# A change to a kernel

A Trainium2 kernel in raw Bass. Each change is traced through the code before it is run; then its result is given, and at the end why.

## The inputs

From the reference program:

~~~python
D_MODEL = 1024
BATCH = 1
SEQ = 512
DEPTH = 2
DEC_BATCH = 8
DEC_SEQ = 4
PAST_LEN = 2048
PAGE_SIZE = 128
N_EVEN = (DEPTH + 1) // 2
N_ODD = DEPTH // 2
CONV_K = 3
EPS = 1e-6
A_WIDTH = D_MODEL // 2
B_HEADS = 8
B_KV_HEADS = 2
B_GROUP = B_HEADS // B_KV_HEADS
B_HEAD_DIM = (D_MODEL // 2) // B_HEADS
WINDOW = 128
AB_SPLITS = [A_WIDTH, 2 * A_WIDTH, 3 * A_WIDTH, 3 * A_WIDTH + B_HEADS * B_HEAD_DIM,
             3 * A_WIDTH + (B_HEADS + B_KV_HEADS) * B_HEAD_DIM]
D_IN_AB = 3 * A_WIDTH + (B_HEADS + 2 * B_KV_HEADS) * B_HEAD_DIM
D_MIX_AB = A_WIDTH + B_HEADS * B_HEAD_DIM
C_HEADS = 8
C_DK = 128
C_DV = D_MODEL // C_HEADS
C_DK_T = C_HEADS * C_DK
C_DV_T = C_HEADS * C_DV
D_IN_C = 2 * C_DK_T + 2 * C_DV_T
HGRN_CHUNK = 64
D_FF = ((8 * D_MODEL // 3 + 255) // 256) * 256
kernel_name = 'hybrid_shortconv_swa_hgrn2_convffn_step'
_drawn_inputs = setup_inputs
def setup_inputs(seed: int = 0) -> dict:
    key = jax.random.key(seed)
    ks = jax.random.split(key, 24)
    f32 = jnp.float32
    def nrm(k, shape, scale=1.0):
        return scale * jax.random.normal(k, shape, f32)
    win_buf = min(WINDOW, PAST_LEN)
    return {
        'x_prompt': nrm(ks[0], (BATCH, SEQ, D_MODEL)),
        'x_sample': nrm(ks[1], (DEC_BATCH, DEC_SEQ, D_MODEL)),
        'state_conv_a': nrm(ks[2], (N_EVEN, DEC_BATCH, CONV_K - 1, A_WIDTH)),
        'cache_swa_k': nrm(ks[3], (N_EVEN, DEC_BATCH, win_buf, B_KV_HEADS, B_HEAD_DIM)),
        'cache_swa_v': nrm(ks[4], (N_EVEN, DEC_BATCH, win_buf, B_KV_HEADS, B_HEAD_DIM)),
        'state_hgrn': nrm(ks[5], (N_ODD, DEC_BATCH, C_HEADS, C_DK, C_DV), 0.3),
        'state_ffn_conv': nrm(ks[6], (DEPTH, DEC_BATCH, CONV_K - 1, D_FF), 0.5),
        'norm_mix_pre': 1.0 + nrm(ks[7], (DEPTH, D_MODEL), 0.02),
        'norm_mix_post': 1.0 + nrm(ks[8], (DEPTH, D_MODEL), 0.02),
        'norm_ffn_pre': 1.0 + nrm(ks[9], (DEPTH, D_MODEL), 0.02),
        'norm_ffn_post': 1.0 + nrm(ks[10], (DEPTH, D_MODEL), 0.02),
        'w_in_ab': nrm(ks[11], (N_EVEN, D_MODEL, D_IN_AB), D_MODEL ** -0.5),
        'conv_a_w': nrm(ks[12], (N_EVEN, CONV_K, A_WIDTH), CONV_K ** -0.5),
        'attn_sinks': nrm(ks[13], (N_EVEN, B_HEADS)),
        'w_out_ab': nrm(ks[14], (N_EVEN, D_MIX_AB, D_MODEL), D_MIX_AB ** -0.5),
        'w_in_c': nrm(ks[15], (N_ODD, D_MODEL, D_IN_C), D_MODEL ** -0.5),
        'hgrn_lb_logits': nrm(ks[16], (DEPTH, C_DK_T)),
        'hgrn_norm_g': 1.0 + nrm(ks[17], (N_ODD, C_DV), 0.02),
        'w_out_c': nrm(ks[18], (N_ODD, C_DV_T, D_MODEL), C_DV_T ** -0.5),
        'w_ffn_up': nrm(ks[19], (DEPTH, D_MODEL, 2 * D_FF), D_MODEL ** -0.5),
        'ffn_conv_w': nrm(ks[20], (DEPTH, CONV_K, D_FF), CONV_K ** -0.5),
        'w_ffn_down': nrm(ks[21], (DEPTH, D_FF, D_MODEL), D_FF ** -0.5),
    }
def setup_inputs(seed=0):
    import zlib
    import numpy as np
    out = dict(_drawn_inputs(seed))
    spreads = {}
    factors = {'norm_ffn_post': 2.914, 'hgrn_norm_g': 5.283}
    for name, (base, spread) in spreads.items():
        noise = np.random.default_rng([zlib.crc32(name.encode()), seed]).standard_normal(out[name].shape)
        drawn = base * np.exp(spread * noise) if base else spread * noise
        out[name] = __import__('jax').numpy.asarray(drawn.astype(out[name].dtype))
    for name, factor in factors.items():
        out[name] = (out[name] * factor).astype(out[name].dtype)
    return out
~~~

## The kernel

This version passes the check below. Parts that the changes do not touch are left out, as marked.

~~~python
from contextlib import ExitStack
import numpy as np
import concourse.bass as bass
from concourse import mybir
F32 = mybir.dt.float32
F32R = mybir.dt.float32r
I32 = mybir.dt.int32
ALU = mybir.AluOpType
ACT = mybir.ActivationFunctionType
AX_X = mybir.AxisListType.X
P = 128
D = 1024
TP, NB, TS = 512, 8, 4
# ... lines 14 to 27 left out
NCH = TP // CH
# ... lines 29 to 32 left out
PHASES = [("in_ab", 18, 8), ("out_ab", 8, 8), ("up0", 2 * KF, 8), ("down0", 2 * KD, KFH),
# ... lines 34 to 52 left out
def half_of(m):
    n, h = divmod(m, 2)
    kt = [k for name, u, k in PHASES if UNIT0[name] <= n < UNIT0[name] + u][0]
    first = (kt + 1) // 2
    return n, h, (0, first)[h], (first, kt - first)[h]
# ... lines 58 to 105 left out
def build(nc, dram):
# ... lines 107 to 113 left out
    with ctx:
        x = sb("x", [P, KD, T])
        rstd = sb("rstd", [P, T])
        S = [sb(f"scratch{i}", [P, T]) for i in range(4)]
# ... lines 118 to 134 left out
        with ExitStack() as at:
# ... lines 136 to 143 left out
            with ExitStack() as a:
# ... lines 145 to 170 left out
                with ExitStack() as b:
# ... lines 172 to 181 left out
                    kt = sb("kt", [P, NCH, P], F32, b)
                    kt_s = sb("kt_s", [3 * NB * TS, P], F32R, b)
# ... lines 184 to 195 left out
        A = [bank(f"aux{i}") for i in range(4)]
# ... lines 197 to 239 left out
        names = ("fl_ready", "sig_ready", "ff_ready", "lf_ready", "G_ready", "eG_ready", "qG_ready",
                 "kd_diff", "kd_exp", "kd_ready", "lev_diff", "lev_exp", "lev_ready", "diag_diff", "diag_exp",
                 "diag_ready", "al_done", "al_taken", "al_copied", "u_done", "us_done", "st_ready", "oc_done",
                 "osq_ready", "ostat_done", "ors_ready", "og_ready", "oy_ready", "oy_hi", "oy_lo",
                 "kdT_done", "kdT_hi", "kdT_copied", "v_hi", "v_lo", "vcT_done", "vcT_copied", "vbd_ready", "gn_ready",
                 "sg_ready", "gs_ready", "s0_scaled", "snew_ready", "lb_ready", "lb_done")
        C = {n: sem(n) for n in names}
# ... lines 247 to 260 left out
        R0, R1, R2 = [slice(i * NB * TS, (i + 1) * NB * TS) for i in range(3)]
# ... lines 262 to 317 left out
        def _(pe):
            def half(m, off, out, moving, kt_base, start, stop, tile_waits=None, ks=None, signal=1, ts=(0, 1), done=None):
                n, half_, _, kts = half_of(m + off if isinstance(off, int) else m)
                slot = slot_of(n) if isinstance(off, int) else n % 2
                if ks is None or 0 in ks:
                    pe.wait_ge(lo_ready, m + 1 + off)
                for k in ks or range(kts):
                    wc = slice(half_at(slot, half_) + k * P, half_at(slot, half_) + (k + 1) * P)
                    kk_ = kt_base + k
                    if tile_waits is not None:
# ... lines 328 to 335 left out
                if done is not None:
# ... lines 337 to 533 left out
                            half(2 * (UNIT0[name] + u) + e, 8 * i, u % 2, h, 4 * e, e == 0, e == 1)
                first_pair(name, norm)
                third_unit(name, norm // 2)
                half(2 * (UNIT0[name] + 2) + 1, 0, 0, h, 4, False, True)
                up(0, (3,))
                with pe.Fori(1, KF // 2) as i:
                    up(i, range(4))
                name = f"down{layer}"
                def down(i, peeled_first):
                    for tile in range(2):
                        pe.wait_ge(evac, TILE0[name] + tile - 1 + 2 * i)
                        if isinstance(i, int) and i == KD // 2 - 1 and tile == 1:
                            n = UNIT0[name] + 2 * KD - 2
                            last_tile([n, n + 1], (g_hi, g_lo), norm + 1)
                            continue
                        for r in range(2):
                            if peeled_first and tile == 0:
                                pe.wait_ge(g_ready, CA + KF * layer + (KFH, KF)[r])
                            for e in range(2):
                                half(2 * (UNIT0[name] + 2 * tile + r) + e, 8 * i, tile, (g_hi, g_lo),
                                     KFH * r + 6 * e, r == 0 and e == 0, r == 1 and e == 1)
                down(0, True)
                with pe.Fori(1, KD // 2 - 1) as i:
                    down(i, False)
                down(KD // 2 - 1, False)
                if layer == 1:
                    stats(norm + 1, 1)
            ffn(0)
            def levels(hd, which):
                b = (1, 2, 3, 0, 1)[which]
                lhs, rhs = (E2, E1) if which == 0 else (lev[which - 1], lev[which - 1])
                for c in range(NCH):
                    cs = slice(c * CH, (c + 1) * CH)
                    if which == 1:
                        mm = pe.matmul(A[b][64 * (c % 2):64 * (c % 2) + 64, 64 * (c // 2):64 * (c // 2) + 64],
                                       lhs[:, c * CH:c * CH + 64], lhs[:, c * CH + 64:(c + 1) * CH], start=True, stop=True)
                    elif which == 2:
                        for n in range(2):
                            at, col = 32 * (2 * n + c % 2), c * CH + 64 * n
                            mm = pe.matmul(A[b][at:at + 32, 32 * (c // 2):32 * (c // 2) + 32], lhs[:, col:col + 32],
                                           lhs[:, col + 32:col + 64], start=True, stop=True)
                    else:
                        for n in range(4):
                            rows, block = slice(32 * n, 32 * n + 32), slice(c * CH + 32 * n, c * CH + 32 * n + 32)
                            out, moving = A[b][rows, block], rhs[:, block]
                            if which:
                                out = A[b][rows, c * 64 + 16 * n:c * 64 + 16 * n + 16]
                                moving = later(moving, SPANS[which - 1])
                            mm = pe.matmul(out, lhs[:, block], moving, start=True, stop=True)
                mm.then_inc(C["al_done"], 1)
            def hgrn_tick(t, prev, cur):
                if prev is not None:
                    if t == 0:
                        pe.wait_ge(C["diag_ready"], 2 * prev + 2)
                        pe.wait_ge(C["kdT_copied"], prev + 1)
                        levels(prev, 0)
                        pe.wait_ge(C["v_hi"], prev + 1)
                        pe.matmul(A[3][0:NB * TS, 0:NB * TS], E2[:, TP:T], E1[:, TP:T], start=True, stop=True
                                  ).then_inc(C["al_done"], 1)
# ... lines 593 to 607 stand in the diff
                        pe.wait_ge(C["vbd_ready"], prev + 1)
                        for z in range(2):
                            pe.matmul(A[z][:, :], kt_s[:], vbd[:, 4 * z:4 * z + 4, :], start=True, stop=True
                                      ).then_inc(C["us_done"], 1)
                        pe.wait_ge(C["qG_ready"], prev + 1)
                        pe.wait_ge(state0_in, 16 * prev + 16)
                        for c in range(NCH):
                            cs = slice(c * CH, (c + 1) * CH)
                            mm = pe.matmul(A[3][:, cs], vt[:, c, :], AT[:, cs], start=True, stop=c == 0)
                            if c:
                                mm = pe.matmul(A[3][:, cs], Sst[:, c - 1, :], qG[:, cs], start=False, stop=True)
                        pe.matmul(A[2][:, 0:NB * TS], vt_s[:], AT_s[:], start=True, stop=False,
                                  skip_group_check=True)
                        for b in range(NB):
                            for i in range(4):
                                rows = slice(32 * i, 32 * i + 32)
                                mm = pe.matmul(A[2][rows, b * TS:(b + 1) * TS], S0[:, b, rows],
                                               qG[:, TP + b * TS:TP + (b + 1) * TS],
                                               start=False, stop=True, skip_group_check=True)
                        mm.then_inc(C["oc_done"], 1)
                    if t == 4:
                        pe.wait_ge(C["snew_ready"], 2 * prev + 2)
                        pe.wait_ge(C["osq_ready"], prev + 1)
                        pe.matmul(A[0][:, 0:H], ones[:], S[2][:, 0:H], start=True, stop=True)
# ... lines 632 to 638 stand in the diff
                        for c in range(NCH):
                            pe.transpose(A[0][:, c * P:(c + 1) * P], kd[:, c * CH:(c + 1) * CH], ident[:])
                        pe.transpose(A[1][0:NB * TS, 0:P], kd[:, TP:T], ident[:]).then_inc(C["kdT_done"], 1)
                    if t == 6:
                        pe.wait_ge(evac, tile("in_c", 2) + 4 * cur)
                        if prev is not None:
                            pe.wait_ge(C["og_ready"], prev + 1)
                        for c in range(NCH):
                            pe.transpose(A[3][:, c * P:(c + 1) * P], vv[:, c * CH:(c + 1) * CH], ident[:])
                        pe.transpose(A[2][0:NB * TS, 0:P], vv[:, TP:T], ident[:]).then_inc(C["vcT_done"], 1)
            def head(hd, prev, units):
                for u in units:
                    pe.wait_ge(evac, TILE0["in_c"] + u - 1 + 4 * hd)
                    for e in range(2):
                        if prev is None and (u, e) == (2, 0):
                            third_unit("in_c", 2)
                        else:
                            half(2 * (UNIT0["in_c"] + u) + e, 8 * hd, u % 2, h, 4 * e, e == 0, e == 1)
                        hgrn_tick(2 * u + e, prev, hd)
            first_pair("in_c", 4)
            head(0, None, (2, 3))
            with pe.Fori(1, HEADS) as hd:
                head(hd, hd - 1, range(4))
            def yc_ready(k):
                return (C["oy_lo"], k + 1)
            m = 2 * UNIT0["out_c"]
            for u in range(2):
                pe.wait_ge(evac, TILE0["out_c"] + u - 1)
                for e in range(2):
                    for t in ((0,), (1, 2), (3,), (4,))[2 * u + e]:
                        hgrn_tick(t, HEADS - 1, None)
                    half(m + 2 * u + e, 0, u, (y_hi, y_lo), 4 * e, e == 0, False, yc_ready if u == 0 else None,
                         ks=range(4 - e), signal=int(m + 2 * u + e == m))
            for u in range(2):
                half(m + 2 * u + 1, 0, u, (y_hi, y_lo), 4, False, True, yc_ready if u == 0 else None,
                     ks=[3], signal=1 + u)
            out_phase("out_c", (y_hi, y_lo), 5, None, first=2)
            ffn(1)
        @block.scalar
        def _(act):
            step = Steps(act_step)
            def split(m, off):
                s = m + off if isinstance(off, int) else m
                if s >= 2 * UNITS:
                    return
                n, h_, kt0, kts = half_of(s)
                if h_ == 0:
                    act.wait_ge(raw_ready[n % 4], 16 * ((m // 2) // 4 + 1) + (off * 2))
                slot = n % 2
                if isinstance(off, int):
                    slot = slot_of(n)
                    slot_free(n, h_, s)
                else:
                    act.wait_ge(half_done, m - 3 + off)
                cols, to = slice(kt0 * P, (kt0 + kts) * P), half_at(slot, h_)
                act.copy(w_hi[slot][:, to:to + kts * P], raw[n % 4][:, cols]).then_inc(hi_ready, 1)
            def slot_free(n, h_, s):
                for out, up in (("out_ab", "up0"), ("out_c", "up1")):
                    u = n - UNIT0[out]
# ... lines 698 to 723 left out
            def norm_root(norm, out, t):
# ... lines 725 to 727 left out
                step.mark(act.activation(out[:, cols(t)], src, ACT.Ln, bias=eps[:], scale=1.0 / (32 * D if pre else D)))
                step.wait(act)
                act.activation(out[:, cols(t)], out[:, cols(t)], ACT.Exp, scale=-0.5).then_inc(rstd_ready, 1)
            def sums_out(pre, t):
                act.wait_ge(sq_summed, 2 * pre - 1 + t)
                act.copy(S[2][:, cols(t)], A[2 + t][:, 0:H]).then_inc(sums_taken, 1)
# ... lines 734 to 762 left out
            def probs_copied(s):
                act.wait_ge(pT_done, s + 2)
                if s < 0:
                    act.copy(pT_s[:].rearrange("p a b -> p (a b)"), A[2][:, 0:2 * P]).then_inc(pT_copied, 1)
                    act.copy(pT_n[:].rearrange("p a b -> p (a b)"), A[3][0:TS, 0:2 * P]).then_inc(pT_copied, 1)
# ... lines 768 to 770 left out
                if s < 2:
                    act.copy(pT[:, 1, :], A[3][:]).then_inc(pT_copied, 2)
                    return
                for c in range(2):
                    act.copy(pT[:, c, :], A[2 + c][:]).then_inc(pT_copied, 1)
# ... lines 776 to 782 left out
            def attention_hi(s):
                act.wait_ge(o_done, s + 2)
                if s < 0:
                    for g in range(2):
# ... lines 787 to 789 left out
                        i_ = act.copy(dst, src.rearrange("p b (j t) -> p b j t", j=GRP))
# ... lines 791 to 793 left out
                act.copy(y_hi[:, 2 * pair:2 * pair + 2, n * WIN:(n + 1) * WIN],
# ... lines 795 to 802 left out
            def vT(part):
                act.wait_ge(vT_done, part + 1)
                if part == 0:
                    act.copy(vtok[:].rearrange("p a b -> p (a b)"), A[2][:]).then_inc(vT_copied, 1)
                else:
                    b = slice(4 * part - 4, 4 * part)
                    act.copy(vnew[:, b, :].rearrange("p a b -> p (a b)"), A[4 - part][0:TS, :]).then_inc(vT_copied, 1)
            for m in range(1, 36):
# ... lines 811 to 824 left out
                if m >= 12 and r == 5:
                    act.wait_ge(evac, tile("in_ab", 8 + 3 * c))
                    act.copy(y_hi[:, GRP + c, :], S[0][:]).then_inc(g_hi_ready, 1)
# ... lines 828 to 929 left out
            def ffn(layer):
                name = f"up{layer}"
                def up(i, s_off, first=False):
                    for u in range(2):
                        pair = CA + KF * layer + u + 2 * i
                        for t in range(4):
# ... lines 936 to 950 left out
                            if t == 3:
                                if first and u == 0:
                                    act.wait_ge(rescaled, RESCALED[name] + 2)
                                else:
                                    act.wait_ge(evac, tile(name, 2 * u + 1) + 4 * i)
                                act.copy(g_hi[:, u + 2 * i, :], S[3][:]).then_inc(g_hi_ready, 1)
                up(0, 0, True)
                act.preload_act_table_set("gelu_apprx_tanh_and_others")
                with act.Fori(1, KF // 2 - 1) as i:
                    up(i, 0)
                up(KF // 2 - 1, 8 * (KF // 2 - 1))
                name = f"down{layer}"
                def down(i, s_off):
                    for e in range(2):
                        if e == 1 and s_off > 0:
                            continue
                        for t in range(4):
                            split(2 * UNIT0[name] + 4 * e + t + 4 + s_off, 8 * i if s_off == 0 else 0)
                        if True:
                            out_tile(tile(name, e) + 2 * i, 3 + 4 * layer, 2 * i + e, e)
                with act.Fori(0, KD // 2 - 1) as i:
                    down(i, 0)
                act.preload_act_table_set("natural_log_exp_and_others")
                down(KD // 2 - 1, 8 * (KD // 2 - 1))
                if layer == 0:
                    after_down(3, gain_col(MIX_PRE, 1), "in_c")
                else:
                    after_down(7)
            ffn(0)
            STEPS_C = 7
            def hgrn_tick(t, prev, cur):
                if prev is not None:
                    if t == 0:
                        act.wait_ge(C["gn_ready"], prev + 1)
                        step.mark(act.activation(sg[:], sg[:], ACT.Exp, scale=-1.0))
                        step.wait(act)
                        step.mark(act.activation(sg[:], sg[:], ACT.Ln, bias=1.0))
                        step.wait(act)
                        act.activation(sg[:], sg[:], ACT.Exp, scale=-1.0).then_inc(C["sg_ready"], 1)
                    if t == 3:
                        act.wait_ge(C["oc_done"], prev + 1)
                        act.activation(S[2][:, 0:TP], A[3][:], ACT.Square)
                        act.activation(S[2][:, TP:T], A[2][:, 0:NB * TS], ACT.Square).then_inc(C["osq_ready"], 1)
                        if cur is not None:
                            act.wait_ge(C["s0_scaled"], prev + 1)
                            act.dma_start(S0[:], dram["state0"][cur, :, :, :]).then_inc(state0_in, 16)
                    if t == 4:
                        act.wait_ge(C["ostat_done"], prev + 1)
                        for z in range(2):
                            step.mark(act.activation(S[3][:, z * H:(z + 1) * H], A[z][:, 0:H], ACT.Ln, bias=eps[:],
                                                       scale=1.0 / P))
                        step.wait(act)
                        act.activation(S[3][:], S[3][:], ACT.Exp, scale=-0.5).then_inc(C["ors_ready"], 1)
                        act.wait_ge(C["snew_ready"], 2 * prev + 2)
                        act.dma_start(dram["o_ss"][prev, :, :, :], Snew[:]).then_inc(state_out, 16)
                        act.dma_start(dram["o_sp"][prev, :, :], Sst[:, NCH - 1, :]).then_inc(state_out, 16)
                if cur is not None:
                    if t == 1:
                        act.wait_ge(C["fl_ready"], cur + 1)
                        step.mark(act.activation(S[0][:], S[0][:], ACT.Exp, scale=-1.0))
                        step.wait(act)
# ... lines 1012 to 1018 stand in the diff
                    act.wait_ge(C["al_done"], 6 * prev + 3)
                    for z in range(2):
                        act.copy(pairs[0:64, z, :, 64:128], wide_[64 * z:64 * z + 64])
                    act.wait_ge(C["al_done"], 6 * prev + 4)
                    for n in range(2):
                        for z in range(2):
                            i_ = act.copy(pairs[64 * n:64 * n + 32, z, :, 64 * n + 32:64 * n + 64],
# ... lines 1026 to 1044 stand in the diff
                if cur is not None:
                    if t == 4:
                        act.wait_ge(C["diag_diff"], cur + 1)
                        act.activation(E1[:], E2[:], ACT.Exp)
                        act.activation(E2[:], E2[:], ACT.Exp, scale=-1.0).then_inc(C["diag_exp"], 1)
                    if 4 <= t <= 7:
                        l = t - 4
                        act.wait_ge(C["lev_diff"], 4 * cur + l + 1)
                        v = lev[l][:].rearrange("p (n a s) -> p n a s", a=2, s=SPANS[l])
                        act.activation(v[:, :, 0, :], v[:, :, 0, :], ACT.Exp, scale=-1.0)
                        act.activation(v[:, :, 1, :], v[:, :, 1, :], ACT.Exp).then_inc(C["lev_exp"], 1)
                    if t == 7:
                        act.wait_ge(state0_in, 16 * cur + 16)
                        act.wait_ge(C["eG_ready"], cur + 1)
                        if prev is not None:
                            act.wait_ge(state_out, 32 * prev + 32)
                        for b in range(NB):
                            last = TP + (b + 1) * TS - 1
# ... lines 1063 to 1068 stand in the diff
                        step.mark(act.copy(v_hi_s[:], A[2][R0, 0:P]))
                        step.wait(act)
                        act.copy(v3_s[R2, :], v_hi_s[:])
                        act.copy(v3_s[R0, :], v_hi_s[:]).then_inc(C["v_hi"], 1)
            def head(hd, prev, s_off):
                for t in range(8):
                    for q in halves_at(t, prev is None):
                        split(2 * UNIT0["in_c"] + q + s_off, 8 * hd if s_off == 0 else 0)
                    if isinstance(hd, int) and hd == 0 and t == 1:
                        norm_root(4, rstd, 1)
                    hgrn_tick(t, prev, hd)
            head(0, None, 0)
            base = step.n
            with act.Fori(1, HEADS - 1) as hd:
                step.n = base + STEPS_C * (hd - 1)
                head(hd, hd - 1, 0)
            step.n = base + STEPS_C * (HEADS - 2)
            head(HEADS - 1, HEADS - 2, 8 * (HEADS - 1))
            assert step.n == base + STEPS_C * (HEADS - 1), step.n - base
            for t in range(6):
                hgrn_tick(t, HEADS - 1, None)
            out_phase("out_c", 5)
            after_out("out_c", 5, gain_col(FFN_PRE, 1), "up1")
            ffn(1)
        @block.vector
        def _(dve):
            step = Steps(dve_step)
            def split(m, off):
                s = m + off if isinstance(off, int) else m
                if s >= 2 * UNITS:
                    return
                n, h_, kt0, kts = half_of(s)
                slot = slot_of(n) if isinstance(off, int) else n % 2
                dve.wait_ge(hi_ready, m + 1 + off)
                cols, to = slice(kt0 * P, (kt0 + kts) * P), slice(half_at(slot, h_), half_at(slot, h_) + kts * P)
                dve.tensor_tensor(w_lo[slot][:, to], raw[n % 4][:, cols], w_hi[slot][:, to], ALU.subtract
                                  ).then_inc(lo_ready, 1)
            def col(c, k):
                return vec[:, c + k:c + k + 1] if isinstance(k, int) else vec[:, bass.ds(k + c, 1)]
            def h_lo_tile(pre, k, c, t=0):
                dve.wait_ge(h_hi_ready, h_count(pre, t, k))
                q = cols(t) if pre else slice(0, T)
                dve.scalar_tensor_tensor(h_lo[:, k, q], x[:, k, q], col(c, k), h_hi[:, k, q], ALU.mult, ALU.subtract
                                         ).then_inc(h_ready, 1)
            def conv(src, w0, w1, count, sample_count):
                dve.wait_ge(tap_ready, count + 1)
                dve.wait_ge(sp_ready, sample_count + 1)
                y = S[1]
                ys = sample(y[:, TP:T])
                step.mark(dve.scalar_tensor_tensor(y[:, 1:TP], src[:, 0:TP - 1], w1, y[:, 1:TP], ALU.mult, ALU.add))
                step.mark(dve.scalar_tensor_tensor(ys, sp[:, :, 1:1 + TS], w1, ys, ALU.mult, ALU.add))
                step.wait(dve)
                dve.scalar_tensor_tensor(y[:, 2:TP], src[:, 0:TP - 2], w0, y[:, 2:TP], ALU.mult, ALU.add)
                dve.scalar_tensor_tensor(ys, sp[:, :, 0:TS], w0, ys, ALU.mult, ALU.add).then_inc(conv_done, 1)
            dve.wait_ge(vec_in, 16)
            for k in range(KD):
                h_lo_tile(0, k, gain_col(MIX_PRE, 0))
                if k < 2:
                    split(2 * k, 0)
# ... lines 1128 to 1409 left out
            def level_q(l, cur):
                dve.wait_ge(C["lev_exp"], 4 * cur + l + 1)
                v, q = [z.rearrange("p (n a s) -> p n a s", a=2, s=SPANS[l]) for z in (lev[l][:], qn[:, 0:TP])]
                dve.tensor_tensor(v[:, :, 1, :], v[:, :, 1, :], q[:, :, 1, :], ALU.mult).then_inc(C["lev_ready"], 1)
# ... lines 1414 to 1432 left out
                gs_ = sample(G[:, TP:T])
                g8 = G[:, 0:TP].rearrange("p (c s) -> p c s", s=8)
                dve.tensor_tensor(E2[:, 0:TP].rearrange("p (c s) -> p c s", s=8), g8,
                                  g8[:, :, 3:4].broadcast_to([P, TP // 8, 8]), ALU.subtract)
                dve.tensor_tensor(sample(E2[:, TP:T]), gs_, gs_[:, :, 1:2].broadcast_to([P, NB, TS]),
                                  ALU.subtract).then_inc(C["diag_diff"], 1)
            def kdT_lo(cur):
                dve.wait_ge(C["kdT_hi"], cur + 1)
                dve.tensor_tensor(kt_s[R2, :], A[1][R0, 0:P], kt_s[R0, :], ALU.subtract).then_inc(C["kdT_copied"], 1)
            def came(b, which):
                dve.tensor_copy(arrival[0:NB * TS, which:which + 1], A[b][0:NB * TS, 0:1])
            def take_level(prev, which):
                b = (1, None, None, 0, 1)[which]
                order = (0, None, None, 2, 3)[which]
                dve.wait_ge(C["al_done"], 6 * prev + which + 1 + (which > 0))
                if order:
                    dve.wait_ge(C["al_copied"], prev + 1)
                    dve.wait_ge(C["al_taken"], 4 * prev + order)
                came(b, which)
                if which == 0:
                    at, al = [z[:].rearrange("p (c t) -> p c t", c=NCH) for z in (AT, A[b])]
                    mask = masks[:, 0:1, :].broadcast_to([P, NCH, CH])
                else:
                    span = SPANS[which - 1]
                    n = CH // (2 * span)
                    at = later(AT[:], span).rearrange("p (c n) s -> p c n s", c=NCH)
                    al = A[b][:, 0:TP // 2].rearrange("p (c n s) -> p c n s", c=NCH, s=span)
                    mask = later(masks[:, which, :], span).rearrange("p (c n) s -> p c n s", c=1)
                    mask = mask.broadcast_to([P, NCH, n, span])
                dve.copy_predicated(at, mask, al).then_inc(C["al_taken"], 1)
            def head_out(t, cur):
                u = t // 2
                out = (S[0], qn, vv, gn)[u]
                if isinstance(cur, int) and cur == 0 and t == 1:
                    first_pair("in_c", (S[0][:], qn[:]))
                    dve.wait_ge(rstd_ready, 10)
                    dve.tensor_tensor(S[0][:], S[0][:], rstd[:], ALU.mult).then_inc(rescaled, 1)
                    dve.wait_ge(rescaled, RESCALED["in_c"] + 1)
                else:
                    dve.wait_ge(half_done, 2 * UNIT0["in_c"] + t + 1 + 8 * cur)
                    dve.tensor_tensor(tok2(out[:]), acc_v[u % 2], tok2(rstd[:]), ALU.mult).then_inc(evac, 1)
                if t == 1:
                    dve.wait_ge(evac, tile("in_c", 0) + 4 * cur)
                    dve.tensor_scalar(S[0][:], S[0][:], -80.0, None, ALU.max).then_inc(C["fl_ready"], 1)
                    if isinstance(cur, int) and cur == 0:
                        dve.tensor_tensor(qn[:], qn[:], rstd[:], ALU.mult).then_inc(rescaled, 1)
                        dve.wait_ge(rescaled, RESCALED["in_c"] + 2)
                if t == 7:
                    dve.wait_ge(evac, tile("in_c", 3) + 4 * cur)
                    dve.tensor_scalar(sg[:], gn[:], -80.0, None, ALU.max).then_inc(C["gn_ready"], 1)
            def hgrn_tick(t, prev, cur):
                if prev is not None:
                    if t == 0:
                        take_level(prev, 0)
                        dve.wait_ge(C["al_done"], 6 * prev + 2)
                        came(3, 5)
                        dve.copy_predicated(AT_s[:], mask_s[:], A[3][0:NB * TS, 0:NB * TS]).then_inc(C["al_taken"], 1)
                        states(prev)
                    if t == 1:
# ... lines 1492 to 1498 stand in the diff
                        dve.wait_ge(C["osq_ready"], prev + 1)
                        dve.wait_ge(C["gs_ready"], prev + 1)
                        dve.scalar_tensor_tensor(sg[:, 0:TP], A[3][:], vec[:, V_NG:V_NG + 1], sg[:, 0:TP],
                                                 ALU.mult, ALU.mult)
                        dve.scalar_tensor_tensor(sg[:, TP:T], A[2][:, 0:NB * TS], vec[:, V_NG:V_NG + 1],
                                                 sg[:, TP:T], ALU.mult, ALU.mult).then_inc(C["og_ready"], 1)
                    if t == 5:
                        dve.wait_ge(C["ors_ready"], prev + 1)
                        dve.wait_ge(C["og_ready"], prev + 1)
# ... lines 1508 to 1514 stand in the diff
                if prev is not None and t == 3:
                    if cur is not None:
                        kd_ops(cur)
                    dve.wait_ge(C["s0_scaled"], prev + 1)
                    for z in range(2):
                        dve.wait_ge(C["us_done"], 2 * prev + 1 + z)
                        half_b = slice(4 * z, 4 * z + 4)
                        dve.tensor_tensor(Snew[:, half_b, :], Snew[:, half_b, :],
                                          A[z][:].rearrange("p (a b) -> p a b", a=4), ALU.add).then_inc(C["snew_ready"], 1)
                    if cur is not None:
                        diag_ops(cur)
                if cur is None:
                    return
                if t == 2:
# ... lines 1529 to 1534 stand in the diff
                    dve.tensor_scalar(S[1][:], S[1][:], F_FLOOR, None, ALU.max).then_inc(C["ff_ready"], 1)
# ... lines 1536 to 1541 stand in the diff
                    kd_ops(cur)
                    diag_ops(cur)
                if t == 4:
                    level_ops(0, cur)
                    level_ops(1, cur)
# ... lines 1547 to 1560 stand in the diff
                    level_q(2, cur)
                    level_q(3, cur)
            def head(hd, prev, s_off):
                for t in range(8):
                    first = prev is None and t < 4
                    if t % 2 and not (first and t == 3):
                        head_out(t, hd)
                    if t == 7 and prev is not None:
                        dve.wait_ge(state_out, 32 * prev + 32)
                    for q in halves_at(t, prev is None):
                        if not (first and t == 1):
                            split(2 * UNIT0["in_c"] + q + s_off, 8 * hd if s_off == 0 else 0)
                    hgrn_tick(t, prev, hd)
            head(0, None, 0)
            base, STEPS_C = step.n, 4
            with dve.Fori(1, HEADS - 1) as hd:
                step.n = base + STEPS_C * (hd - 1)
                head(hd, hd - 1, 0)
            step.n = base + STEPS_C * (HEADS - 2)
            head(HEADS - 1, HEADS - 2, 8 * (HEADS - 1))
            assert step.n == base + STEPS_C * (HEADS - 1), step.n - base
            for t in range(6):
                hgrn_tick(t, HEADS - 1, None)
            out_phase("out_c", 3)
            after_out("out_c", 5, 1, "up1")
            ffn(1)
        @block.gpsimd
        def _(pool):
            pool.memset(ones[:], 1.0).then_inc(set_up, 1)
            pool.memset(eps[:], EPS).then_inc(set_up, 1)
            pool.memset(qbd[:], 0.0).then_inc(set_up, 1)
            step = Steps(pool_step)
            def add_squares(norm):
                i = (norm + 1) // 2
                if norm:
                    pool.wait_ge(stat_done, 2 * norm)
                pool.wait_ge(sq_ready, SQ0[i] + 2)
                pool.tensor_tensor(S[2][:], S[0][:], S[1][:], ALU.add).then_inc(sq_added, 2)
                for t in range(2 if norm % 4 == 1 else 1):
                    q = cols(t) if norm % 4 == 1 else slice(0, T)
                    for k in range(2, KD - 1):
                        pool.wait_ge(sq_ready, SQ0[i] + 1 + k + (KD - 3) * t)
                        pool.wait_ge(sq_added, AD0[i] + k + (KD - 3) * t)
                        pool.tensor_tensor(S[2][:, q], S[2][:, q], S[k % 2][:, q], ALU.add).then_inc(sq_added, 1)
            def conv_side(src, state, tail, count, input_out, ready=evac):
                pool.wait_ge(ready, input_out)
                if not isinstance(count, int) or count:
                    pool.wait_ge(conv_done, count)
                step.mark(pool.tensor_copy(sp[:, :, 0:2], state()))
                step.mark(pool.tensor_copy(sp[:, :, 2:2 + TS], sample(src[:, TP:T])))
                step.wait(pool)
                step.mark(pool.tensor_copy(tail(), src[:, TP - 2:TP]))
                pool.tensor_copy(state(), sp[:, :, TS:TS + 2]).then_inc(sp_ready, 1)
            add_squares(0)
            pool.wait_ge(const_in, 48)
            pool.wait_ge(evac, tile("in_ab", 3))
            pool.wait_ge(rescaled, 2)
            pool.wait_ge(set_up, 3)
            for g in range(2):
# ... lines 1620 to 1664 left out
            def hgrn(prev, cur):
                if prev is not None:
                    pool.wait_ge(C["sg_ready"], prev + 1)
                    pool.tensor_tensor(sg[:], sg[:], gn[:], ALU.mult).then_inc(C["gs_ready"], 1)
                if cur is not None:
                    pool.wait_ge(C["kd_exp"], cur + 1)
                    pool.tensor_tensor(kd[:], kd[:], kk[:], ALU.mult).then_inc(C["kd_ready"], 1)
                if cur is not None:
                    if prev is None:
# ... lines 1674 to 1677 left out
                    for l in range(4):
                        key_level(l, cur)
                        if l == 0:
                            if prev is not None:
# ... lines 1682 to 1684 left out
            def key_level(l, cur):
                pool.wait_ge(C["lev_exp"], 4 * cur + l + 1)
                v, k_ = [z.rearrange("p (n a s) -> p n a s", a=2, s=SPANS[l]) for z in (lev[l][:], kk[:, 0:TP])]
                pool.tensor_tensor(v[:, :, 0, :], v[:, :, 0, :], k_[:, :, 0, :], ALU.mult).then_inc(C["lev_ready"], 1)
# ... lines 1689 to 1702 left out
def _layouts(a):
    f = {k: np.asarray(v) for k, v in a.items()}
    xt = np.concatenate([f["x_prompt"][0], f["x_sample"].reshape(NB * TS, D)], 0).T
    def units(w, cols, kt=8):
        out = []
        for r0, c in cols:
            blk = w[r0:r0 + kt * P, c] if isinstance(c, np.ndarray) else w[r0:r0 + kt * P, c:c + P]
            out.append(blk.reshape(kt, P, P).transpose(1, 0, 2).reshape(P, kt * P))
# ... lines 1711 to 1768 left out
~~~

## The check

Each version is built for the chip and then run in the instruction-level simulator with its race detector on. The run must end, and the outputs must be finite and agree with the reference within bounds. A version can fail by a data race, a semaphore race, a deadlock, NaN or inf, wrong values, a read of memory that it has not written, or a refusal by the build. The simulator fills memory that was never written with NaN and refuses most reads of bytes that still belong to an earlier tile.

## Change 1, to the kernel above

~~~diff
--- before.py
+++ after.py
@@ -593,15 +593,12 @@
                         for c in range(NCH):
                             mm = pe.matmul(A[0][:, c * P:(c + 1) * P], kt[:, c, :], vt[:, c, :], start=True, stop=True)
                         mm.then_inc(C["u_done"], 1)
-                    if t == 1:
+                    if t == 2:
                         pe.wait_ge(C["lev_ready"], 8 * prev + 8)
                         pe.wait_ge(C["al_taken"], 4 * prev + 2)
-                        levels(prev, 1)
-                        levels(prev, 2)
-                    if t == 2:
                         pe.wait_ge(C["st_ready"], prev + 1)
-                        levels(prev, 3)
-                        levels(prev, 4)
+                        for which in range(1, 5):
+                            levels(prev, which)
                     if t == 3:
                         pe.wait_ge(C["al_copied"], prev + 1)
                         pe.wait_ge(C["al_taken"], 4 * prev + 4)
@@ -632,7 +629,7 @@
                         pe.matmul(A[1][:, 0:H], ones[:], S[2][:, H:T], start=True, stop=True
                                   ).then_inc(C["ostat_done"], 1)
                 if cur is not None:
-                    if t == (6 if prev is None else 5):
+                    if t == 6:
                         pe.wait_ge(C["kd_ready"], cur + 1)
                         if prev is not None:
                             pe.wait_ge(C["ors_ready"], prev + 1)
@@ -1012,7 +1009,11 @@
                         step.mark(act.activation(S[1][:], S[0][:], ACT.Ln, bias=1.0))
                         step.wait(act)
                         act.activation(S[1][:], S[1][:], ACT.Exp, scale=-1.0).then_inc(C["sig_ready"], 1)
-                if prev is not None and t == 1:
+                if cur is not None:
+                    if t == 2:
+                        act.wait_ge(C["ff_ready"], cur + 1)
+                        act.activation(S[1][:], S[1][:], ACT.Ln).then_inc(C["lf_ready"], 1)
+                if prev is not None and t == 2:
                     wide_, narrow = [z[:, 0:s].rearrange("p (c s) -> p c s", c=2) for z, s in ((A[2], 128), (A[3], 64))]
                     pairs = AT[:].rearrange("p (c r t) -> p r c t", c=2, r=2)
                     act.wait_ge(C["al_taken"], 4 * prev + 2)
@@ -1026,19 +1027,11 @@
                                           narrow[32 * (2 * n + z):32 * (2 * n + z) + 32])
                     i_.then_inc(C["al_copied"], 1)
                 if cur is not None:
-                    if t == 2:
-                        act.wait_ge(C["ff_ready"], cur + 1)
-                        act.activation(S[1][:], S[1][:], ACT.Ln).then_inc(C["lf_ready"], 1)
                     if t == 3:
                         act.wait_ge(C["G_ready"], cur + 1)
                         act.activation(eG[:], G[:], ACT.Exp).then_inc(C["eG_ready"], 1)
                         act.wait_ge(C["kd_diff"], cur + 1)
                         act.activation(kd[:], kd[:], ACT.Exp).then_inc(C["kd_exp"], 1)
-                    if t == 5:
-                        act.wait_ge(C["kdT_done"], cur + 1)
-                        act.copy(kt[:].rearrange("p a b -> p (a b)"), A[0][:])
-                        act.copy(kt_s[R1, :], A[1][R0, 0:P])
-                        act.copy(kt_s[R0, :], A[1][R0, 0:P]).then_inc(C["kdT_hi"], 1)
                 if prev is not None and t == 5:
                     act.wait_ge(C["oy_ready"], prev + 1)
                     act.copy(y_hi[:, prev, :], S[3][:]).then_inc(C["oy_hi"], 1)
@@ -1063,6 +1056,10 @@
                             i_ = act.activation(Snew[:, b, :], S0[:, b, :], ACT.Copy, scale=eG[:, last:last + 1])
                         i_.then_inc(C["s0_scaled"], 1)
                     if t == 6:
+                        act.wait_ge(C["kdT_done"], cur + 1)
+                        act.copy(kt[:].rearrange("p a b -> p (a b)"), A[0][:])
+                        act.copy(kt_s[R1, :], A[1][R0, 0:P])
+                        act.copy(kt_s[R0, :], A[1][R0, 0:P]).then_inc(C["kdT_hi"], 1)
                         act.wait_ge(C["vcT_done"], cur + 1)
                         act.copy(vt[:].rearrange("p a b -> p (a b)"), A[3][:])
                         act.copy(vt_s[:], A[2][R0, 0:P]).then_inc(C["vcT_copied"], 1)
@@ -1492,7 +1489,7 @@
                         dve.wait_ge(C["v_lo"], prev + 1)
                         v3 = v3_s[:].rearrange("p (a b) -> p a b", a=1).broadcast_to([3 * NB * TS, NB, P])
                         dve.tensor_tensor(vbd[:], v3, own[:], ALU.mult).then_inc(C["vbd_ready"], 1)
-                    if t == 2:
+                    if t == 2 and cur is None:
                         take_level(prev, 3)
                         take_level(prev, 4)
                     if t == 4:
@@ -1508,7 +1505,6 @@
                         dve.tensor_tensor(S[3][:], S[3][:], sg[:], ALU.mult).then_inc(C["oy_ready"], 1)
                         if cur is not None:
                             level_ops(2, cur)
-                            kdT_lo(cur)
                         dve.wait_ge(C["oy_hi"], prev + 1)
                         dve.tensor_tensor(y_lo[:, prev, :], S[3][:], y_hi[:, prev, :], ALU.subtract
                                           ).then_inc(C["oy_lo"], 1)
@@ -1529,6 +1525,8 @@
                     dve.wait_ge(C["sig_ready"], cur + 1)
                     one_lb = lb[:, 7, cur:cur + 1] if isinstance(cur, int) else lb[:, 7, bass.ds(cur, 1)]
                     low = lb[:, 6, cur:cur + 1] if isinstance(cur, int) else lb[:, 6, bass.ds(cur, 1)]
+                    if prev is not None:
+                        dve.wait_ge(C["lev_ready"], 8 * prev + 8)
                     dve.scalar_tensor_tensor(kk[:], S[0][:], one_lb, S[1][:], ALU.mult, ALU.mult)
                     step.mark(dve.tensor_scalar(S[1][:], S[1][:], one_lb, low, ALU.mult, ALU.add))
                     step.wait(dve)
@@ -1536,6 +1534,9 @@
                     if prev is None:
                         dve.wait_ge(const_c, 64)
                         dve.wait_ge(set_up, 5)
+                    else:
+                        take_level(prev, 3)
+                        take_level(prev, 4)
                     dve.wait_ge(C["lf_ready"], cur + 1)
                     dve.tensor_tensor_scan(G[:], keep[:], S[1][:], 0.0, ALU.mult, ALU.add).then_inc(C["G_ready"], 1)
                 if prev is None and t == 3:
@@ -1547,14 +1548,13 @@
                 if t == 5:
                     if prev is None:
                         level_ops(2, cur)
-                    if prev is None:
-                        kdT_lo(cur)
                     level_q(0, cur)
                     dve.wait_ge(C["diag_exp"], cur + 1)
                     dve.tensor_tensor(E2[:], E2[:], kk[:], ALU.mult).then_inc(C["diag_ready"], 1)
                 if t == 6:
                     level_ops(3, cur)
                     level_q(1, cur)
+                    kdT_lo(cur)
                     dve.wait_ge(C["v_hi"], cur + 1)
                     dve.tensor_tensor(v3_s[R1, :], vt_s[:], v_hi_s[:], ALU.subtract).then_inc(C["v_lo"], 1)
                 if t == 7:
~~~

### Trace

1. The hunks, in diff order.
   - PE, aux matmuls: the t=1 block goes. `levels(prev, 1..4)` all run at t=2 behind `lev_ready`, `al_taken` 4p+2 and `st_ready`; banks A[2], A[3], A[0], A[1].
   - PE, kd transposes: always t=6 (was 5 with a previous head); banks A[0], A[1].
   - ACT: `Ln` on S[1] now precedes the pair copies from A[2]/A[3] into AT, which move from t=1 to t=2.
   - ACT: the kt/kt_s copies move from t=5 to t=6, ahead of the vt copies.
   - DVE: `take_level` 3 and 4 stay first at t=2 only when `cur is None`.
   - DVE: `kdT_lo(cur)` leaves t=5 and goes into t=6.
   - DVE t=2: new wait `lev_ready` 8p+8 before `kk`; `take_level` 3, 4 follow `ff_ready`.

2. Counts of `al_done`. Per head, PE adds 1 for level 0, 1 for the sample product, then 1 for each of levels 1 to 4. ACT waits 6p+3 and 6p+4. `take_level(3)` waits 6p+3+1+1 = 6p+5, and `take_level(4)` waits 6p+6. For p=0 that is 3, 4, 5, 6; p=3: 21, 22, 23, 24; p=7: 45, 46, 47, 48. The issue order on PE is unchanged, so each wait names the same matmul as before. PE is the only incrementer and its matmuls complete in program order, as the Trainium skill's TensorE page states.

3. Can levels 3 and 4 overwrite banks still being read? Level 3 writes A[0], which held the state product at t=0. `pe.wait_ge(C["st_ready"], prev + 1)` now precedes all four levels, so the protection is earlier than before. Level 4 writes A[1], read by `take_level(prev, 0)`, whose increment is 4p+1; `al_taken` 4p+2 covers it. Level 2 writes A[3], read by the `AT_s` predicated copy, which supplies exactly the second count. Level 1 writes A[2], last read through `v_hi_s`; PE waited `v_hi` p+1 at t=0.

4. Does a bank conflict arise between PE running ahead and ACT? The Trainium skill's PSUM page warns that a collision is by bank and quadrant, reads included. ACT reads A[2] after level 1 finishes while PE writes A[3], then reads A[3] after level 2 finishes while PE writes A[0] and A[1]. The next PE writes to A[2] and A[3] are at t=3, behind `al_copied` p+1. DVE reads A[0] and A[1] only after counts 5 and 6. The banks stay apart.

5. Per head, AT has three writers: DVE level 0, ACT pairs, DVE levels 3 and 4. ACT waits `al_taken` 4p+2. `take_level(3)` waits `al_copied` p+1 and `al_taken` 4p+2; `take_level(4)` waits 4p+3. PE reads AT at t=3 after 4p+4. The chain is complete in both the steady and the `cur is None` form.

6. Is there a cycle at t=2 with a current head? ACT: waits `ff_ready`, does `Ln`, then waits for PE. DVE: waits `lev_ready`, writes `kk` and S[1], increments `ff_ready`, then waits for PE and `al_copied`, then `lf_ready`. PE: waits `lev_ready`, `al_taken` and `st_ready`, all given at DVE t=0 or earlier heads. Thus ff, then Ln, with PE levels independent, then pair copies, then `take_level`, then the scan. Had ACT kept copies before `Ln` it would still resolve; the printed order resolves too.
   The weight halves: PE's t=2 half precedes its tick and needs `lo_ready`; both `head` loops on ACT and DVE split before calling `hgrn_tick`. DVE already waited on PE's t=2 levels in the earlier placement. ACT's splits for that tick must precede DVE's through `hi_ready`. No wait turns back.

7. `kk` is now written before `take_level`. Who still reads the old bytes? Pool's `kd*kk` and four `key_level` calls, and DVE's own `E2*kk`. `lev_ready` gains 4 from Pool and 4 from DVE `level_q` per head, so 8p+8 needs every one: p=0 gives 8, p=6 gives 56. The kd product precedes the key levels on Pool's queue; its semaphore is also waited by PE before the t=6 transposes, whose completion reaches DVE through ACT's `kdT_hi`. DVE's `E2*kk` belongs to t=5 and feeds `diag_ready`; DVE is a strict FIFO, and its own later `level_q(3)` increment at t=7 is in the awaited total. The line `dve.wait_ge(C["lev_ready"], 8 * prev + 8)` replaces the protection formerly inherited from `take_level(3)`. The next head's increments come only after this tick, so no foreign increment can meet it.

8. S[1] is changed by DVE before the levels are taken. Its source is ACT's Exp, awaited by `sig_ready`; the levels read `lev`, E1 and E2, not S[1]. G is still scanned after both takes. The `lev` tiles, read by PE later than before, are rewritten from t=4, after DVE saw 6p+6.

9. The kd transposes at t=6 reuse A[0] and A[1]. The last users are the t=4 statistics, read by ACT before `ors_ready` p+1, which still gates PE. kd stays intact from `kd_ready` on; its next writer is `kd_ops` at the next t=3. Any wait inside `kd_ops` is left out, but PE t=0 of the next head waits `kdT_copied`, and the later `al_done` reaches DVE. That orders it.

10. Consumers at t=6: ACT waits `kdT_done`, copies A[0] and A[1], increments `kdT_hi`; DVE `kdT_lo` waits it before reading A[1] and kt_s R0. PE next touches A[0] or A[1] at t=0 behind `kdT_copied`. Does ACT stall DVE? ACT t=6 needs `lev_diff` 4c+3, from `level_ops(2)` at DVE t=5, and PE's t=6, whose `evac` count comes from DVE t=5 and `og_ready` from t=4. DVE then reaches `v_hi`, which ACT supplies after. No cycle. Old kt and kt_s were read by PE at t=0 and t=3 of this head loop, before its t=6 transposes, so their overwrite is ordered.

11. First head: `prev is None`, so no take and no new wait; PE already transposed at t=6 and ACT formerly waited at t=5. ACT t=5 has no wait on it now. Does DVE need it earlier? `kdT_lo` also sits at t=6, consistent.
   Last drain: `cur is None`; PE runs ticks 1 and 2 together before the half, ACT copies pairs at t=2, DVE takes at t=2. No kdT call is made.

12. Step bookkeeping: the moved ACT operations carry no `step.mark`, so 7 per head stands; DVE keeps 4. Operands and sizes are unchanged, so the build has nothing new to refuse.

13. Forecast: no fault remains. The riskiest new access is DVE's earlier `kk` write over Pool's reads, closed by the added `lev_ready` 8p+8 wait; next is the merged level block over A[0], closed by `st_ready`. A pass is expected.

Verdict before the run: it passes the check (chance of passing: 91 in 100).

### Result

The version passed the check. It also gave the right result on a Trainium2 chip.

## Why change 1 passed

A near version failed with a data race:

~~~text
RaceCondition: Single-core race (core 0)
WRITE(c_kk) without proper synchronization with prior op READ(c_kk) which is Pool instruction #174, but this WRITE is only synchronized with Pool instructions through #173.
Prior Instruction I-9834 :  PL TensorTensor wait:S[lev_exp]>=1 out=[dt.float32@lev0_set:[[512, 128], [128, 4], [1, 64]]] in=[dt.float32@lev0_set:[[512, 128], [128, 4], [1, 64]], dt.float32@c_kk_set:[[544, 128], [128, 4], [1, 64]]] op=AluOpType.mult  update:S[lev_ready]++1
[cut]
~~~

From that version to this one:

~~~diff
--- before.py
+++ after.py
@@ -1526,4 +1526,6 @@
                     one_lb = lb[:, 7, cur:cur + 1] if isinstance(cur, int) else lb[:, 7, bass.ds(cur, 1)]
                     low = lb[:, 6, cur:cur + 1] if isinstance(cur, int) else lb[:, 6, bass.ds(cur, 1)]
+                    if prev is not None:
+                        dve.wait_ge(C["lev_ready"], 8 * prev + 8)
                     dve.scalar_tensor_tensor(kk[:], S[0][:], one_lb, S[1][:], ALU.mult, ALU.mult)
                     step.mark(dve.tensor_scalar(S[1][:], S[1][:], one_lb, low, ALU.mult, ALU.add))
~~~

The easiest place to break was the DVE write of `kk` at t=2. Each `key_level` call on Pool multiplies a `lev` tile by `kk` and increments `lev_ready`. Before the change, `take_level(prev, 3)` ran first at t=2. Its `al_done` wait was met only by PE matmuls issued after `pe.wait_ge(C["lev_ready"], 8 * prev + 8)`, so it also ordered the `kk` write behind those reads.

The change puts both takes after `ff_ready`, hence after the `kk` write. The added `dve.wait_ge(C["lev_ready"], 8 * prev + 8)` restores the order directly. Per head, Pool gives 4 increments and `level_q` gives 4, so 8 is reached for head 0 only when all of them have come.

The near version differs by that wait alone. Its message names the unordered WRITE(c_kk) and a Pool multiply that waits `lev_exp>=1` and reads `c_kk` in 4 blocks of 64, which is head 0's `key_level(0, cur)`. DVE was synchronized only through Pool #173, the `E1` product issued just before it. The writing instruction is not printed in full; it is likely head 1's `scalar_tensor_tensor(kk[:], ...)`.

The deciding rule, a write must wait for completion of another engine's earlier reads, comes from the message; the counts come from the code.

The trace in hindsight. The forecast was right. Step 7 decided it: it found that the `kk` write had lost the order inherited from `take_level(3)`, counted 4 plus 4 increments, and named the new wait. The near version's race confirms that need. The counts recompute: `al_done` 6p+3 to 6p+6, `lev_ready` 8 for p=0 and 56 for p=6. Step 9 rested partly on the left-out body of `kd_ops`, and step 6's source for `st_ready` on the left-out `states`. The clean run settles both for the simulator, along with the cycle doubts of steps 6 and 10. The chip run gave the right result.

To carry over. When a wait-bearing block moves below a write on the same engine, list which other engines' reads that wait also ordered, and check that all of those reads are still ordered before the write, for example by a direct wait with the full count of those readers or by a wait on another engine that had itself waited for them.
